# A change to a kernel

A Trainium2 kernel in raw Bass. Each change is traced through the code before it is run; then its result is given, and at the end why.

## The inputs

From the reference program:

~~~python
D_MODEL = 1024
BATCH = 1
SEQ = 256
DEPTH = 2
N_MEM = 256
D_FF = 2816
EPS = 1e-6
GLA_HEADS = 4
GLA_DK = D_MODEL // 2 // GLA_HEADS
GLA_DV = D_MODEL // GLA_HEADS
GLA_GATE_RANK = 16
GLA_GATE_TAU = 16.0
GLA_CHUNK = 64
MLA_HEADS = 8
MLA_Q_RANK = 384
MLA_KV_RANK = 256
MLA_NOPE = 128
MLA_ROPE = 64
MLA_DV = 128
ROPE_BASE = 10000.0
Q_BLOCK = 128
MEM_HEADS = 4
MEM_DH = 128
MEM_Q_WIDTH = MEM_HEADS * MEM_DH
MIX_WIDTH = D_MODEL + MEM_Q_WIDTH
GLA_WIDTHS = (GLA_HEADS * GLA_DK, GLA_HEADS * GLA_DK, GLA_HEADS * GLA_DV,
              GLA_GATE_RANK, GLA_HEADS * GLA_DV, MEM_Q_WIDTH)
GLA_IN = sum(GLA_WIDTHS)
GLA_SPLITS = tuple(int(c) for c in np.cumsum(GLA_WIDTHS)[:-1])
MLA_WIDTHS = (MLA_Q_RANK, MLA_KV_RANK, MLA_ROPE, MEM_Q_WIDTH)
MLA_IN = sum(MLA_WIDTHS)
MLA_SPLITS = tuple(int(c) for c in np.cumsum(MLA_WIDTHS)[:-1])
N_GLA = (DEPTH + 1) // 2
N_MLA = DEPTH // 2
HEAD_DIM = 64
N_TOK_HEADS = 12
N_KV_HEADS = 3
GQA_GROUP = N_TOK_HEADS // N_KV_HEADS
def setup_inputs(seed=0):
    out = dict(first_inputs(seed))
    for name, value in second_inputs(seed + 1).items():
        if name != "x":
            out[name + "_2"] = value
    return out
def setup_inputs(seed=0):
    import zlib
    import numpy as np
    out = dict(_drawn_inputs(seed))
    spreads = {}
    factors = {'ffn1_norm': 2.892,
     'ffn2_norm': 3.92,
     'mem_norm': 8.0,
     'memq_norm': 8.0,
     'memk_norm': 8.0,
     'gla_out_norm': 4.428,
     'mla_q_norm': 8.0,
     'mla_kv_norm': 7.179,
     'mla_qn_norm': 8.0,
     'mla_qr_norm': 8.0,
     'mla_kn_norm': 8.0,
     'mla_kr_norm': 8.0,
     'mem_norm_g_2': 6.487,
     'g_mix_post_2': 20.883,
     'attn_sink_2': 64.0,
     'qk_norm_g_2': 38.906,
     'g_ffn_pre_2': 10.334,
     'g_ffn_post_2': 22.27}
    for name, (base, spread) in spreads.items():
        noise = np.random.default_rng([zlib.crc32(name.encode()), seed]).standard_normal(out[name].shape)
        drawn = base * np.exp(spread * noise) if base else spread * noise
        out[name] = __import__('jax').numpy.asarray(drawn.astype(out[name].dtype))
    for name, factor in factors.items():
        out[name] = (out[name] * factor).astype(out[name].dtype)
    return out
~~~

## The kernel

This version passes the check below. Parts that the changes do not touch are left out, as marked.

~~~python
from contextlib import ExitStack
import numpy as np
import concourse.bass as bass
from concourse import mybir
ALU = mybir.AluOpType
ACT = mybir.ActivationFunctionType
F32 = mybir.dt.float32
F32R = mybir.dt.float32r
U32 = mybir.dt.uint32
AX_X = mybir.AxisListType.X
P = 128
S = 256
TT = S // P
# ... lines 14 to 19 left out
NB = 4
RAW, RING, LEAD = 3, 6, 3
GH, GDK, GDV, GC, GTAU, GRANK = 4, 128, 256, 64, 16.0, 16
MH, NOPE, ROPE, MDV, QR, KVR = 8, 128, 64, 128, 384, 256
XH, XD = 4, 128
CW = QR + KVR + ROPE
QH, KH, HD = 12, 3, 64
QW, KW, MW = QH * HD, KH * HD, 4 * HD
INW = QW + 2 * KW + MW
MASKED = -1e30
def rotation(pos, dims, theta):
    inv = (1.0 / theta ** (np.arange(0, dims, 2, dtype=np.float32) / np.float32(dims))).astype(np.float32)
    ang = pos.astype(np.float32)[:, None] * inv[None, :]
# ... lines 33 to 35 left out
def constants():
    pos = np.arange(S)
    q, k = pos[:, None], pos[None, :]
    cm, sm = rotation(pos, ROPE, 10000.0)
    ca, sa = rotation(pos, HD // 4, 500000.0)
    cr, sr = rotation(pos // 64, HD // 2, 10000.0)
    cc, sc = rotation(pos % 64, HD // 2, 10000.0)
    j, i = np.arange(P)[:, None] % GC, np.arange(GC)[None, :]
    parts = {
        "ident": np.eye(P),
        "causal": by_token(np.where(k <= q, 0.0, MASKED)),
        "band": by_token(np.where(np.abs(q - k) <= 128, 0.0, MASKED)),
        "carry": np.broadcast_to((pos % GC != 0)[None, :], (P, S)),
# ... lines 49 to 53 left out
    at, n = {}, 0
    for name, a in parts.items():
        at[name] = (n, n + a.shape[1])
        n += a.shape[1]
    return at, np.concatenate([np.asarray(a, np.float32) for a in parts.values()], 1)
# ... lines 59 to 62 left out
GAIN_AT = {}
# ... lines 64 to 68 left out
ROW_AT = {"qr": 0, "kr": 64, "qk": 128, "sink": 256}
ROW_W = 256 + QH
def statistics():
    s = []
    for i in range(2):
        s += [(f"mem{i}", "act", 2, D), (f"memk{i}", "dve", TT * XH, XD), (f"ffn1{i}", "act", 2, D),
              (f"mix{i}", "act", 2, D)]
        if i == 0:
            s += [("gla", "act", TT * GH, GDV), ("memq0", "dve", TT * XH, XD)]
        else:
            s += [("cq", "act", 2, QR), ("ckv", "act", 2, KVR), ("kr", "act", 2, ROPE),
                  ("qn", "dve", TT * MH, NOPE), ("qr", "dve", TT * MH, ROPE),
                  ("kn", "dve", TT * MH, NOPE), ("memq1", "dve", TT * XH, XD)]
        s += [(f"ffn2{i}", "act", 2, D)]
    s += [("mem2", "act", 2, D)]
    for b in range(2):
        s += [(f"pre{b}", "act", 2, D)]
        if b == 1:
            s += [("bqk", "dve", TT * (QH + KH), HD)]
        s += [(f"post{b}", "act", 2, D), (f"fpre{b}", "act", 2, D), (f"fpost{b}", "act", 2, D)]
    at, col, index = {}, 0, {"act": 0, "dve": 0}
    for n, (name, who, cols, mean) in enumerate(s):
        index[who] += 1
        at[name] = (n + 1, index[who], who, col, cols, mean)
        col += cols
    return at, col
STAT, STAT_W = statistics()
def model(s):
    for i in range(2):
# ... lines 98 to 105 left out
        s.out(12, "add")
# ... lines 107 to 116 left out
    def rows(self, m, per=1):
# ... lines 118 to 183 left out
def build(nc, units, x_in, mem_in, mem2_in, const_in, gain_in, row_in, alpha_in, post_in, out):
    NU = units.shape[0]
    with ExitStack() as ctx:
        def sb(name, shape, dt=F32):
            return ctx.enter_context(nc.sbuf_tensor(name, shape, dt))
        def sem(name):
            return ctx.enter_context(nc.semaphore(name))
        ps = ctx.enter_context(nc.psum_tensor("ps", [P, 8, 512], F32))
        ps_y = ps[:, 0:4, :].rearrange("p (t j) c -> p t (j c)", t=TT)
# ... lines 193 to 196 left out
        rows = sb("rows", [P, TT, D])
        junk = sb("junk", [P, D])
        act_hi = sb("act_hi", [P, 12, S], F32R)
        act_lo = sb("act_lo", [P, 12, S], F32R)
        sil = sb("sil", [P, 2, S])
        hid = sb("hid", [P, 2, S])
        hid_hi = sb("hid_hi", [P, 2, S], F32R)
        hid_lo = sb("hid_lo", [P, 2, S], F32R)
        arena = sb("arena", [P, 11264])
        prob = sb("prob", [P, NB, TT, S])
        probT = sb("probT", [P, 2, TT, S])
        kmT = sb("kmT", [P, 4, S])
        vm = sb("vm", [P, TT, 512])
        qm = sb("qm", [P, TT, 512])
        qmT = sb("qmT", [P, 4, S])
# ... lines 212 to 214 left out
        row = sb("row", [P, ROW_W])
        alpha = sb("alpha", [GRANK, 512])
        lowT = sb("lowT", [GRANK, S])
# ... lines 218 to 222 left out
        top = sb("top", [P, NB, TT])
        total = sb("total", [P, NB, TT])
        inv = sb("inv", [P, NB, TT])
        es = sb("es", [P, NB, TT])
        def c_(name):
            a, b = CONST_AT[name]
            return const[:, a:b]
        ident = c_("ident")
        def a_(at, n):
            return arena[:, at:at + n]
# ... lines 233 to 259 left out
        score_done = sem("score_done")
        top_ready = sem("top_ready")
        exp_done = sem("exp_done")
        prob_ready = sem("prob_ready")
        probT_done = sem("probT_done")
        probT_ready = sem("probT_ready")
        head_done = sem("head_done")
        head_hi = sem("head_hi")
        head_lo = sem("head_lo")
# ... lines 269 to 281 left out
        def arena3(at, t, n):
            return a_(at, t * n).rearrange("p (t n) -> p t n", t=t)
# ... lines 284 to 287 left out
        m_c = arena3(M_C, TT, CW)
        m_q = arena3(M_Q, TT, MH * (NOPE + ROPE))
        m_kv = arena3(M_Q, TT, MH * (NOPE + MDV))
        m_qnT, m_qrT, m_knT, m_krT = (arena3(M_QN, MH, S), arena3(M_QR, MH // 2, S), arena3(M_KN, MH, S),
                                      a_(M_KR, S))
        b_p, b_qT, b_kT = arena3(B_P, TT, INW), arena3(B_QT, QH // 2, S), arena3(B_KT, KH, S)
        b_kd = a_(B_KD, TT * KH * 2 * HD).rearrange("p (t k e d) -> p t k e d", t=TT, k=KH, e=2)
# ... lines 295 to 309 stand in the diff
                r, g = slice(64 * (h % 2), 64 * (h % 2) + 64), h // (QH // KH)
# ... lines 311 to 323 stand in the diff
            return [[src[:, t, k * width:(k + 1) * width] for t in range(TT)] for k in range(n)]
        @block.sync
        def _(sp):
            def load(u, slot, value=None):
                sp.dma_start(raw[:, slot, :], units[u]).then_inc(raw_landed[slot], 16)
            for u in range(RING):
                if u >= RAW:
# ... lines 331 to 343 left out
        def _(pool):
            nc.gpsimd.memset(minus_half[:], -0.5).then_inc(half_ready, 1)
            pool.wait_ge(half_ready, 1)
            class Stages:
                mems = posts = xs = 0
                done = set()
                def stats(self, *names):
                    for name in names:
                        n, index, who, col, cols, mean = STAT[name]
                        pool.wait_ge(ss_act if who == "act" else ss_dve, index)
                        nc.gpsimd.tensor_scalar(means[:, col:col + cols], sums[:, col:col + cols], 1.0 / mean, EPS,
                                                ALU.mult, ALU.add).then_inc(mean_ready, 1)
# ... lines 356 to 396 left out
        def _(act):
# ... lines 398 to 400 left out
            act.dma_start(row[:], row_in.partition_broadcast(P)).then_inc(params_landed, 16)
            act.dma_start(alpha[:], alpha_in).then_inc(params_landed, 16)
            class Stages:
                u = used = 0
                g = th = 0
                pd = xs = gu = hd = rs = jobs = mems = steps = 0
                junked = 0
                def step(self, ins):
                    ins.then_inc(act_step, 1)
                    self.steps += 1
                    act.wait_ge(act_step, self.steps)
# ... lines 412 to 424 left out
                def take_hi(self, gains, dst):
                    for pair in pairs(list(enumerate(gains))):
                        self.g += 1
                        act.wait_ge(turned, self.g)
                        for n, (k, col) in enumerate(pair):
                            src = ps[:, 6 + (self.g - 1) % 2, n * S:(n + 1) * S]
                            scale = 1.0 if col is None else gain[:, col:col + 1]
                            ins = nc.scalar.activation(act_hi[:, dst + k, :], src, ACT.Copy, scale=scale)
                        ins.then_inc(turn_hi, 1)
                def squares(self, name, src):
                    for t, s_ in enumerate(src):
                        n, col = STAT[name][1], STAT[name][3]
                        self.square(s_, sums[:, col + t:col + t + 1], t == len(src) - 1)
                def square(self, src, total_, last):
                    if self.junked:
                        act.wait_ge(junked, self.junked)
                    ins = nc.scalar.activation(junk[:, 0:src.shape[-1]], src, ACT.Square, accum_out=total_)
# ... lines 442 to 446 left out
                def norm(self, name, g, k, src=None):
                    if src is None:
                        src = x
# ... lines 450 to 453 left out
                    self.squares(name, [src[:, t, :] for t in range(TT)])
                    at = GAIN_AT[g] + k
                    self.take_hi(range(at, at + KD), 0)
# ... lines 457 to 478 left out
                def ffn(self, name, g, k, end):
                    self.norm(name, g, k)
                    def chunk(c, i, i2, base, used):
                        act.wait_ge(unit_used, i * RING + used)
                        nc.scalar.activation(sil[:, c % 2, :], ps[:, 4 + c % 2, 0:S], ACT.Silu).then_inc(sil_ready, 1)
                        act.wait_ge(hid_ready, base + 1 + i2)
# ... lines 485 to 519 left out
                def gla(self):
                    self.split(9)
                    self.projected(9)
                    nc.scalar.activation(a_(G_Q, 1024), ps[:, 0:2, :].rearrange("p a b -> p (a b)"), ACT.Copy,
                                         scale=GDK ** -0.5).then_inc(evac_act, 1)
                    act.wait_ge(gla_dve, 2)
                    self.step(nc.scalar.activation(a_(G_B, 1024), a_(G_A, 1024), ACT.Abs))
                    self.step(nc.scalar.activation(a_(G_B, 1024), a_(G_B, 1024), ACT.Exp, scale=-1.0))
# ... lines 528 to 531 left out
                    nc.scalar.activation(decay[:], last, ACT.Exp, scale=1 / GTAU)
                    for dst, src, sc in ((G_QI, G_A, 1), (G_KJ, G_A, -1), (G_QX, G_B, 1), (G_KD, G_C, 1)):
                        nc.scalar.activation(a_(dst, 1024), a_(src, 1024), ACT.Exp,
                                             scale=sc / GTAU).then_inc(gla_act, 1)
# ... lines 536 to 548 left out
                    at = GAIN_AT["gla_out_norm"]
                    self.take_hi([at + k % 2 for k in range(KD)], 0)
                def pd_dve(self):
                    return EVAC_DVE_GLA
                def mla(self):
# ... lines 554 to 558 left out
                    self.squares("kr", [m_c[:, t, QR + KVR:] for t in range(TT)])
                    self.project(4, [(0, 512, qm)], 512)
                    self.take_hi([GAIN_AT["mla_q_norm"] + k for k in range(3)]
                                 + [GAIN_AT["mla_kv_norm"] + k for k in range(2)], 0)
                    self.project(3, [(0, 1024, m_q[:, :, 0:1024])], 1024)
                    self.project(2, [(0, 512, m_q[:, :, 1024:1536])], 512)
                    self.g += 4 + 2 + 1
# ... lines 566 to 585 stand in the diff
                                       else prob[:, j % NB, t, :])
# ... lines 587 to 606 stand in the diff
        @block.vector
        def _(dve):
            V = nc.vector
            class Stages:
                u = used = g = th = ea = xs = gu = jobs = rr = steps = posts = 0
                def step(self, ins):
                    ins.then_inc(dve_step, 1)
                    self.steps += 1
                    dve.wait_ge(dve_step, self.steps)
# ... lines 616 to 627 left out
                def take_lo(self, gains, dst):
                    for pair in pairs(list(enumerate(gains))):
# ... lines 630 to 632 left out
                        for n, (k, col) in enumerate(pair):
                            src = ps[:, 6 + (self.g - 1) % 2, n * S:(n + 1) * S]
                            ins = V.scalar_tensor_tensor(out=act_lo[:, dst + k, :], in0=src,
                                                         scalar=gain[:, col:col + 1],
                                                         in1=act_hi[:, dst + k, :].bitcast(F32),
                                                         op0=ALU.mult, op1=ALU.subtract)
                        ins.then_inc(turn_taken, 1)
                def take(self, dsts):
                    for pair in pairs(dsts):
                        self.g += 1
                        dve.wait_ge(turned, self.g)
                        for n, (d, col) in enumerate(pair):
                            src = ps[:, 6 + (self.g - 1) % 2, n * S:(n + 1) * S]
                            if col is None:
                                ins = V.tensor_copy(d, src)
                            else:
                                ins = V.tensor_scalar(d, src, gain[:, col:col + 1], None, ALU.mult)
                        ins.then_inc(turn_taken, 1)
                def scaled(self, name, src):
                    n, _, _, col, _, _ = STAT[name]
                    dve.wait_ge(rstd_ready, n)
                    for t in range(TT):
                        V.tensor_scalar(rows[:, t, 0:src.shape[-1]], src[:, t, :], rstd[:, col + t:col + t + 1], None,
                                        ALU.mult).then_inc(rows_ready, 1)
                def norm(self, name, g, k, src=None):
                    self.scaled(name, x if src is None else src)
                    at = GAIN_AT[g] + k
                    self.take_lo(range(at, at + KD), 0)
# ... lines 661 to 667 left out
                def square_sums(self, name, src, heads, width, tmp):
                    n, _, _, col, cols, _ = STAT[name]
                    for t in range(TT):
                        d = tmp[:, t, 0:heads * width].rearrange("p (h w) -> p h w", h=heads)
                        self.step(V.tensor_tensor(d, src[:, t], src[:, t], ALU.mult))
                        ins = V.tensor_reduce(sums[:, col + t * heads:col + (t + 1) * heads], d, AX_X, ALU.add)
                    ins.then_inc(ss_dve, 1)
                def scale_heads(self, name, src, dst, heads, width):
                    n, _, _, col, cols, _ = STAT[name]
                    dve.wait_ge(rstd_ready, n)
                    for t in range(TT):
                        r = rstd[:, col + t * heads:col + (t + 1) * heads].unsqueeze(2).to_broadcast([P, heads, width])
                        ins = V.tensor_tensor(dst[:, t], src[:, t], r, ALU.mult)
                    return ins
                def memory(self, i):
# ... lines 683 to 688 left out
                    k4 = km.rearrange("p t (h d) -> p t h d", h=XH)
                    self.square_sums(f"memk{i}", k4, XH, XD, rows)
                    self.scale_heads(f"memk{i}", k4, k4, XH, XD).then_inc(rows_ready, 1)
                    self.take([(kmT[:, h, :], GAIN_AT["memk_norm"] + i) for h in range(XH)])
# ... lines 693 to 697 left out
                def ffn(self, name, g, k, end):
                    self.norm(name, g, k)
                    def hidden(c, i2, base):
                        dve.wait_ge(sil_ready, base + 1 + i2)
                        V.tensor_tensor(hid[:, c % 2, :], sil[:, c % 2, :], ps[:, 4 + c % 2, S:2 * S],
                                        ALU.mult).then_inc(hid_ready, 1)
                    def low(c, i2, base):
                        dve.wait_ge(hid_hi_ready, base + 1 + i2)
# ... lines 706 to 737 left out
                def end(self, end):
# ... lines 739 to 741 left out
                    if end.startswith(("post", "fpost")):
# ... lines 743 to 746 left out
                        for t in range(TT):
                            ins = V.scalar_tensor_tensor(out=rows[:, t, :], in0=ps_y[:, t, :],
                                                         scalar=rstd[:, col + t:col + t + 1], in1=gpost[:],
                                                         op0=ALU.mult, op1=ALU.mult)
                        ins.then_inc(evac_dve, 1)
                        self.ea_dve_wait()
                        ins = V.tensor_tensor(x[:], x[:], rows[:], ALU.add)
                    else:
                        ins = V.scalar_tensor_tensor(out=x[:], in0=ps_y, scalar=0.5 if end == "half" else 1.0,
                                                     in1=x[:], op0=ALU.mult, op1=ALU.add)
# ... lines 757 to 762 left out
                def ea_dve_wait(self):
                    self.step(V.nop() if False else V.memset(inv[:, 0, 0:1], 0.0))
# ... lines 765 to 768 left out
                def gla(self):
                    self.split(9)
                    self.projected(9)
                    V.tensor_copy(lowT[:], ps[0:GRANK, 4, 0:S]).then_inc(gla_dve, 1)
                    V.tensor_copy(a_(G_K, 1024), ps[:, 2:4, :].rearrange("p a b -> p (a b)")).then_inc(evac_dve, 1)
                    self.ea += 1
                    dve.wait_ge(gla_pe, 1)
                    at = GAIN_AT["gla_b_alpha"]
                    for h in range(GH):
                        ins = V.tensor_scalar(a_(G_A + h * S, S), ps[:, 4 + h // 2, (h % 2) * S:(h % 2 + 1) * S],
                                              gain[:, at + h:at + h + 1], None, ALU.add)
# ... lines 780 to 782 left out
                    self.step(V.scalar_tensor_tensor(out=a_(G_A, 1024), in0=a_(G_A, 1024), scalar=0.0,
                                                     in1=a_(G_B, 1024), op0=ALU.min, op1=ALU.subtract))
                    for h in range(GH):
                        ins = V.tensor_tensor_scan(a_(G_B + h * S, S), c_("carry"), a_(G_A + h * S, S), 0.0,
                                                   ALU.mult, ALU.add)
                    self.step(ins)
# ... lines 789 to 796 left out
                    for n, (dst, src) in enumerate(((G_QI, G_Q), (G_KJ, G_K), (G_QX, G_Q), (G_KD, G_K))):
                        dve.wait_ge(gla_act, 2 + n)
                        V.tensor_tensor(a_(dst, 1024), a_(dst, 1024), a_(src, 1024), ALU.mult).then_inc(gla_dve, 1)
# ... lines 800 to 803 left out
                    self.step(V.memset(a_(G_S, 512), 0.0))
                    dve.wait_ge(gla_pe, 2)
                    mask = c_("tril").bitcast(U32).unsqueeze(1).to_broadcast([P, 8, GC])
                    V.copy_predicated(a_(G_S, 512).rearrange("p (m i) -> p m i", i=GC), mask,
                                      ps[:, 5, :].rearrange("p (m i) -> p m i", i=GC)).then_inc(gla_dve, 1)
                    for t in range(TT):
                        self.g += 1
                        dve.wait_ge(turned, self.g)
                        V.tensor_copy(g_kdT[:, t].rearrange("p h d -> p (h d)"),
                                      ps[:, 6 + (self.g - 1) % 2, :]).then_inc(turn_taken, 1)
                    u4 = ps[:, 4:6, :].rearrange("p a (b v) -> p (a b) v", v=GDV)
                    for n in range(3):
                        dve.wait_ge(gla_pe, 3 + n)
                        for h in range(GH):
                            if n == 0:
                                ins = V.tensor_copy(g_state[:, h, 0, :], u4[:, h, :])
                            else:
                                ins = V.scalar_tensor_tensor(out=g_state[:, h, n, :], in0=g_state[:, h, n - 1, :],
                                                             scalar=decay[:, 4 * h + n:4 * h + n + 1],
                                                             in1=u4[:, h, :], op0=ALU.mult, op1=ALU.add)
# ... lines 824 to 830 left out
                    for t in range(TT):
                        for h in range(GH):
                            w = slice(h * GDV, (h + 1) * GDV)
                            ins = V.scalar_tensor_tensor(out=rows[:, t, w], in0=ps_y[:, t, w],
                                                         scalar=rstd[:, col + t * GH + h:col + t * GH + h + 1],
                                                         in1=g_r[:, t, w], op0=ALU.mult, op1=ALU.mult)
                        ins.then_inc(rows_ready, 1)
                    at = GAIN_AT["gla_out_norm"]
                    self.take_lo([at + k % 2 for k in range(KD)], 0)
                def memory_heads(self, i):
                    q4 = qm[:].rearrange("p t (h d) -> p t h d", h=XH)
# ... lines 842 to 848 stand in the diff
                    c_2, d_ = (rows[:, 1, k * 512:k * 512 + n].rearrange("p (h c) -> p h c", h=heads) for k in range(2))
                    cb, sb_ = (y.unsqueeze(1).to_broadcast([P, heads, half]) for y in (cos, sin))
                    V.tensor_tensor(a, v[:, :, 0, :], cb, ALU.mult)
                    V.tensor_tensor(b, v[:, :, 1, :], sb_, ALU.mult)
                    V.tensor_tensor(c_2, v[:, :, 0, :], sb_, ALU.mult)
                    self.step(V.tensor_tensor(d_, v[:, :, 1, :], cb, ALU.mult))
                    V.tensor_tensor(v[:, :, 0, :], a, b, ALU.subtract)
                    self.step(V.tensor_tensor(v[:, :, 1, :], c_2, d_, ALU.add))
                def mla(self):
                    self.project(8, [(0, CW, m_c)], CW)
                    self.project(4, [(0, 512, qm)], 512)
                    for name, a, b in (("cq", 0, QR), ("ckv", QR, QR + KVR)):
                        n, _, _, col, _, _ = STAT[name]
                        dve.wait_ge(rstd_ready, n)
                        for t in range(TT):
                            ins = V.tensor_scalar(rows[:, t, a:b], m_c[:, t, a:b], rstd[:, col + t:col + t + 1],
                                                  None, ALU.mult)
# ... lines 866 to 872 left out
                    qn, qr = q4[:, :, :, 0:NOPE], q4[:, :, :, NOPE:]
                    self.square_sums("qn", qn, MH, NOPE, rows)
                    self.square_sums("qr", qr, MH, ROPE, rows)
                    self.scale_heads("qn", qn, qn, MH, NOPE).then_inc(rows_ready, 1)
                    self.step(self.scale_heads("qr", qr, qr, MH, ROPE))
                    kr = m_c[:, :, QR + KVR:]
                    n, _, _, col, _, _ = STAT["kr"]
                    for t in range(TT):
                        g = row[:, ROW_AT["qr"]:ROW_AT["qr"] + ROPE].unsqueeze(1).to_broadcast([P, MH, ROPE])
                        V.tensor_tensor(qr[:, t], qr[:, t], g, ALU.mult)
                        self.step(V.scalar_tensor_tensor(out=kr[:, t], in0=kr[:, t],
                                                         scalar=rstd[:, col + t:col + t + 1],
                                                         in1=row[:, ROW_AT["kr"]:ROW_AT["kr"] + ROPE],
                                                         op0=ALU.mult, op1=ALU.mult))
                        cos, sin = (c_(k)[:, t * 32:(t + 1) * 32] for k in ("cos_m", "sin_m"))
# ... lines 888 to 892 left out
                        ins = V.tensor_copy(m_c[:, t, 512:640].rearrange("p (e w) -> p e w", e=2),
                                            kr[:, t].unsqueeze(1).to_broadcast([P, 2, ROPE]))
                    self.step(ins)
                    V.tensor_copy(m_c[:, 1, 0:512], rows[:, 1, 0:512]).then_inc(rows_ready, 1)
                    self.take([(m_qnT[:, h, :], GAIN_AT["mla_qn_norm"]) for h in range(MH)])
                    self.take([(m_qrT[:, h, :], None) for h in range(MH // 2)])
                    self.take([(m_krT, None)])
                    self.project(2, [(0, 1024, m_kv[:, :, 0:1024])], 1024)
                    self.project(2, [(0, 1024, m_kv[:, :, 1024:2048])], 1024)
                    dve.wait_ge(evac_act, self.ea)
                    kn = m_kv.rearrange("p t (h w) -> p t h w", h=MH)[:, :, :, 0:NOPE]
# ... lines 904 to 910 stand in the diff
                    dve.wait_ge(evac_act, self.ea)
                    H = QH + KH
                    qk = b_p[:, :, 0:H * HD].rearrange("p t (h w) -> p t h w", h=H)
                    if b == 1:
                        self.square_sums("bqk", qk, H, HD, rows)
                        self.step(self.scale_heads("bqk", qk, qk, H, HD))
                        for t in range(TT):
                            for h0, h1, at in ((0, QH, 0), (QH, H, HD)):
                                g = row[:, ROW_AT["qk"] + at:ROW_AT["qk"] + at + HD].unsqueeze(1)
                                ins = V.tensor_tensor(qk[:, t, h0:h1], qk[:, t, h0:h1],
                                                      g.to_broadcast([P, h1 - h0, HD]), ALU.mult)
                        self.step(ins)
                    for t in range(TT):
                        if b == 0:
                            w = HD // 8
                            self.rotate(qk[:, t, :, 0:2 * w].rearrange("p h (e c) -> p h e c", e=2), H, w,
                                        *(c_(k)[:, t * w:(t + 1) * w] for k in ("cos_a", "sin_a")))
                        else:
                            for s in range(2):
                                self.rotate(qk[:, t, :, 32 * s:32 * s + 32].rearrange("p h (e c) -> p h e c", e=2),
                                            H, 16, *(c_(k)[:, t * 32 + 16 * s:t * 32 + 16 * s + 16]
                                                     for k in ("cos_b", "sin_b")))
                    for t in range(TT):
                        ins = V.tensor_copy(b_kd[:, t], qk[:, t, QH:H].unsqueeze(2).to_broadcast([P, KH, 2, HD]))
                    ins.then_inc(rows_ready, 1)
# ... lines 936 to 947 stand in the diff
                                                          ALU.add))
                            self.step(V.reciprocal(inv[:, j % NB, :], total[:, j % NB, :]))
                            for t in range(TT):
# ... lines 951 to 978 stand in the diff
            model(Stages())
        @block.tensor
        def _(pe):
            T = nc.tensor
            class Stages:
                u = g = pd = ea = ed = xs = gu = jobs = rr = 0
# ... lines 985 to 996 left out
                def turn(self, tiles):
                    for pair in pairs(tiles):
# ... lines 999 to 1001 left out
                        for n, tile in enumerate(pair):
                            for t in range(TT):
                                at = n * S + t * P
                                ins = T.transpose(ps[:, 6 + (self.g - 1) % 2, at:at + P], tile[t], ident)
# ... lines 1006 to 1011 left out
                def norm(self, name, g, k, src=None):
                    self.ready_rows(2)
                    self.turn(turn_tiles(rows, KD))
                def project(self, n_kt, width, per=1, kt0=0):
# ... lines 1016 to 1018 left out
                    for k in range(n_kt):
# ... lines 1020 to 1023 left out
                        for t in range(TT):
                            tok = slice(t * P, (t + 1) * P)
                            hi, lo = act_hi[:, kt0 + k, tok], act_lo[:, kt0 + k, tok]
                            for a_part, w_part, s0, s1 in ((hi, whi, True, False), (hi, wlo, False, False),
                                                           (lo, whi, False, True)):
                                for j, (a, b) in enumerate(pieces):
                                    ins = T.matmul(ps[:, 2 * t + j, 0:b - a], a_part,
# ... lines 1031 to 1034 left out
                def memory(self, i):
# ... lines 1036 to 1041 left out
                    self.turn(turn_tiles(km, XH))
# ... lines 1043 to 1052 left out
                def ffn(self, name, g, k_, end):
# ... lines 1054 to 1056 left out
                    def columns(slot, out_, last_inc=None):
                        for k in range(KD):
                            w = slice(k * P, (k + 1) * P)
                            T.matmul(out_, whi[:, slot, w], act_hi[:, k, :], start=k == 0, stop=False)
                            T.matmul(out_, whi[:, slot, w], act_lo[:, k, :], start=False, stop=False)
                            ins = T.matmul(out_, wlo[:, slot, w], act_hi[:, k, :], start=False, stop=k == KD - 1)
                        return ins
                    def gate_up(c, slots, i, waits):
                        for n, slot in enumerate(slots):
                            pe.wait_ge(lo_ready, waits[n] + i * RING)
                            columns(slot, ps[:, 4 + c % 2, n * S:(n + 1) * S]).then_inc(unit_used, 1)
                    def down(c, slot, i, wait, base, first=False, last=False):
                        pe.wait_ge(hid_lo_ready, base + i * 2)
                        pe.wait_ge(lo_ready, wait + i * RING)
                        for t in range(TT):
                            tok = slice(t * P, (t + 1) * P)
                            for h_part, w_part, s0, s1 in ((hid_hi, whi, True, False), (hid_hi, wlo, False, False),
                                                           (hid_lo, whi, False, True)):
                                for j in range(2):
                                    ins = T.matmul(ps[:, 2 * t + j, :], h_part[:, c % 2, tok],
# ... lines 1077 to 1097 left out
                def out(self, n, end):
                    pe.wait_ge(head_lo, self.jobs)
                    self.project(n, 1024)
                    self.xs += 1
                    if end != "add":
                        self.ed += 1
                def gla(self):
                    self.banks_free()
                    self.all_taken()
                    for m in range(2 * GH + 1):
                        slot = self.unit()
                        out_ = ps[:, m // 2, (m % 2) * S:(m % 2 + 1) * S]
                        for k in range(KD):
                            w = slice(k * P, (k + 1) * P)
                            T.matmul(out_, whi[:, slot, w], act_hi[:, k, :], start=k == 0, stop=False)
                            T.matmul(out_, whi[:, slot, w], act_lo[:, k, :], start=False, stop=False)
                            ins = T.matmul(out_, wlo[:, slot, w], act_hi[:, k, :], start=False, stop=k == KD - 1)
# ... lines 1115 to 1117 left out
                    for h in range(GH):
                        ins = T.matmul(ps[:, 4 + h // 2, (h % 2) * S:(h % 2 + 1) * S], alpha[:, h * P:(h + 1) * P],
# ... lines 1120 to 1123 left out
                    qi, kj, qx, kd = (arena3(g, GH, S) for g in (G_QI, G_KJ, G_QX, G_KD))
                    pe.wait_ge(gla_dve, 5)
                    for h in range(GH):
                        for t in range(TT):
                            for e in range(2):
                                i0 = t * P + e * GC
                                at = (h * TT + t) * GC
                                ins = T.matmul(ps[e * GC:(e + 1) * GC, 5, at:at + GC], kj[:, h, i0:i0 + GC],
# ... lines 1132 to 1134 left out
                    for t in range(TT):
                        self.g += 1
                        pe.wait_ge(turn_taken, self.g - 2)
                        for h in range(GH):
                            ins = T.transpose(ps[:, 6 + (self.g - 1) % 2, h * P:(h + 1) * P],
# ... lines 1140 to 1143 left out
                    for n in range(3):
# ... lines 1145 to 1147 left out
                        for h in range(GH):
                            ins = T.matmul(ps[:, 4 + h // 2, (h % 2) * GDV:(h % 2 + 1) * GDV], g_kdT[rows_, t, h, :],
# ... lines 1150 to 1157 left out
                    for t in range(TT):
                        for h in range(GH):
                            for e in range(2):
# ... lines 1161 to 1163 left out
                                ins = T.matmul(o, g_sT[r, h, t, :], g_v[r, t, h * GDV:(h + 1) * GDV],
                                               start=True, stop=n == 0)
                                if n > 0:
                                    ins = T.matmul(o, qx[:, h, n * GC:(n + 1) * GC], g_state[:, h, n - 1, :],
                                                   start=False, stop=True)
                    ins.then_inc(gla_pe, 1)
                    self.ready_rows(2)
                    self.turn(turn_tiles(rows, KD))
# ... lines 1172 to 1178 stand in the diff
                    self.project(KD, 512, 2)
                    self.evacs(1, 1)
                    self.ready_rows(1)
                    self.turn(turn_tiles(rows, 5))
                    self.project(3, 1024)
                    self.evacs(1, 1)
                    self.project(3, 512, 2)
                    self.evacs(1, 1)
                    self.ready_rows(1)
                    self.turn([[m_q[:, t, h * 192:h * 192 + NOPE] for t in range(TT)] for h in range(MH)])
                    self.ready_rows(1)
                    self.turn(turn_tiles(m_c, 4))
                    self.turn([[m_c[:, t, 512:640] for t in range(TT)]])
                    self.project(2, 1024, kt0=3)
                    self.evacs(1, 1)
                    self.project(2, 1024, kt0=3)
# ... lines 1195 to 1201 stand in the diff
                    self.project(KD, INW - 1024, 2)
                    self.evacs(1, 1)
                    self.ready_rows(1)
                    self.turn(turn_tiles(b_p, QH // 2))
# ... lines 1206 to 1217 stand in the diff
                                pe.wait_ge(exp_done, base + j - NB + 1)
                            for t in range(TT):
                                for m, (q, k) in enumerate(job["parts"]):
# ... lines 1221 to 1228 stand in the diff
                            for k in range(TT):
                                for t in range(TT):
# ... lines 1231 to 1244 stand in the diff
            model(Stages())
XS = 10
EVAC_DVE_GLA = 5
EVAC_DVE_C = 7
EVAC_ACT_GLA = 2
def kernel(**inputs):
    import concourse.bacc as _bacc
# ... lines 1252 to 1257 left out
    for name, cols in GAINS:
        gains.append(w[name].reshape(cols, P).T)
    const = constants()[1]
    rows = np.concatenate([w["mla_qr_norm"].ravel(), w["mla_kr_norm"].ravel(), w["qk_norm_g_2"].ravel(),
                           w["attn_sink_2"].ravel()])[None]
# ... lines 1263 to 1276 left out
    return np.ascontiguousarray(got.transpose(1, 0, 2)).reshape(1, S, D)
~~~

## The check

Each version is built for the chip and then run in the instruction-level simulator with its race detector on. The run must end, and the outputs must be finite and agree with the reference within bounds. A version can fail by a data race, a semaphore race, a deadlock, NaN or inf, wrong values, a read of memory that it has not written, or a refusal by the build. The simulator fills memory that was never written with NaN and refuses most reads of bytes that still belong to an earlier tile.

## Change 1, to the kernel above

~~~diff
--- before.py
+++ after.py
@@ -295,15 +295,16 @@
         mem_rows, km = arena3(A_MEM, TT, D), arena3(A_KM, TT, 512)
         def memory_jobs(i):
             return [dict(parts=[(qmT[:, h, :], kmT[:, h, :])], v=[vm[:, t, h * XD:(h + 1) * XD] for t in range(TT)],
-                         rows=(0, XD), kt=8 + h, mask=None, sink=None) for h in range(XH)], XD ** -0.5
+                         rows=(0, XD), kt=8 + h, mask=None, sink=None, scale=XD ** -0.5) for h in range(XH)]
         def mla_jobs():
             jobs = []
             for h in range(MH):
                 r = slice(64 * (h % 2), 64 * (h % 2) + 64)
                 v = [m_kv[:, t, h * 256 + NOPE:(h + 1) * 256] for t in range(TT)]
                 jobs.append(dict(parts=[(m_qnT[:, h, :], m_knT[:, h, :]), (m_qrT[r, h // 2, :], m_krT[r, :])],
-                                 v=v, rows=(0, MDV), kt=h, mask=c_("causal"), sink=None))
-            return jobs, (NOPE + ROPE) ** -0.5
+                                 v=v, rows=(0, MDV), kt=h, mask=c_("causal"), sink=None,
+                                 scale=(NOPE + ROPE) ** -0.5))
+            return jobs
         def gqa_jobs(b):
             jobs = []
             for h in range(QH):
@@ -311,13 +312,17 @@
                 v = [b_p[:, t, QW + KW + g * HD:QW + KW + (g + 1) * HD] for t in range(TT)]
                 jobs.append(dict(parts=[(b_qT[r, h // 2, :], b_kT[r, g, :])], v=v, rows=(r.start, HD), kt=h // 2,
                                  mask=c_("band") if b == 0 else None,
-                                 sink=row[:, ROW_AT["sink"] + h:ROW_AT["sink"] + h + 1] if b == 0 else None))
+                                 sink=row[:, ROW_AT["sink"] + h:ROW_AT["sink"] + h + 1] if b == 0 else None,
+                                 scale=HD ** -0.5))
             for h in range(4):
                 r = slice(64 * (h % 2), 64 * (h % 2) + 64)
                 v = [vm[:, t, b * 256 + h * HD:b * 256 + (h + 1) * HD] for t in range(TT)]
                 jobs.append(dict(parts=[(qmT[r, h // 2, :], kmT[r, 2 * b + h // 2, :])], v=v, rows=(r.start, HD),
-                                 kt=QH // 2 + h // 2, mask=None, sink=None))
-            return jobs, HD ** -0.5
+                                 kt=QH // 2 + h // 2, mask=None, sink=None, scale=HD ** -0.5))
+            return jobs
+        def head_out(j, a, m):
+            at = (j // 2 % 2) * S
+            return ps[a:a + m, 6 + j % 2, at:at + S]
         def pairs(tiles):
             return [tiles[n:n + 2] for n in range(0, len(tiles), 2)]
         def turn_tiles(src, n, width=P):
@@ -566,20 +571,20 @@
                     self.project(2, [(0, 1024, m_kv[:, :, 0:1024])], 1024)
                     self.project(2, [(0, 1024, m_kv[:, :, 1024:2048])], 1024)
                     self.g += 4
-                    self.attention(*mla_jobs())
+                    self.attention(mla_jobs())
                 def memory_heads(self, i):
                     self.g += 2
-                    self.attention(*memory_jobs(i))
+                    self.attention(memory_jobs(i))
                 def gqa(self, b):
                     self.project(8, [(0, 1024, b_p[:, :, 0:1024])], 1024)
                     self.project(4, [(0, INW - 1024, b_p[:, :, 1024:INW])], INW - 1024)
                     self.g += 3 + 2 + 1
-                    self.attention(*gqa_jobs(b))
-                def attention(self, jobs, scale):
+                    self.attention(gqa_jobs(b))
+                def attention(self, jobs):
                     n, base = len(jobs), self.jobs
-                    for s in range(n + 3):
-                        if s < n:
-                            j, job = s, jobs[s]
+                    for s in range(n + 5):
+                        if 1 <= s <= n:
+                            j, job = s - 1, jobs[s - 1]
                             act.wait_ge(top_ready, base + j + 1)
                             for t in range(TT):
                                 src = (ps[:, j % NB, t * S:(t + 1) * S] if job["mask"] is None
@@ -587,20 +592,20 @@
                                 if job["sink"] is not None:
                                     nc.scalar.activation(es[:, j % NB, t:t + 1], job["sink"], ACT.Exp,
                                                          bias=top[:, j % NB, t:t + 1])
-                                ins = nc.scalar.activation(prob[:, j % NB, t, :], src, ACT.Exp, scale=scale,
+                                ins = nc.scalar.activation(prob[:, j % NB, t, :], src, ACT.Exp, scale=job["scale"],
                                                            bias=top[:, j % NB, t:t + 1],
                                                            accum_out=total[:, j % NB, t:t + 1])
                             ins.then_inc(exp_done, 1)
-                        if 2 <= s < n + 2:
-                            j = s - 2
+                        if 4 <= s < n + 4:
+                            j = s - 4
                             act.wait_ge(probT_done, base + j + 1)
                             nc.scalar.activation(probT[:, j % 2, :, :].rearrange("p k q -> p (k q)"),
                                                  ps[:, 4 + j % 2, :], ACT.Copy).then_inc(probT_ready, 1)
-                        if s >= 3:
-                            j, job = s - 3, jobs[s - 3]
+                        if s >= 5:
+                            j, job = s - 5, jobs[s - 5]
                             a, m = job["rows"]
                             act.wait_ge(head_done, base + j + 1)
-                            nc.scalar.activation(act_hi[a:a + m, job["kt"], :], ps[a:a + m, 6 + j % 2, 0:S],
+                            nc.scalar.activation(act_hi[a:a + m, job["kt"], :], head_out(j, a, m),
                                                  ACT.Copy).then_inc(head_hi, 1)
                     self.jobs += n
             model(Stages())
@@ -842,7 +847,7 @@
                     self.square_sums(f"memq{i}", q4, XH, XD, rows)
                     self.scale_heads(f"memq{i}", q4, q4, XH, XD).then_inc(rows_ready, 1)
                     self.take([(qmT[:, h, :], GAIN_AT["memq_norm"] + i) for h in range(XH)])
-                    self.attention(*memory_jobs(i))
+                    self.attention(memory_jobs(i))
                 def rotate(self, v, heads, half, cos, sin):
                     n = heads * half
                     a, b = (rows[:, 0, k * 512:k * 512 + n].rearrange("p (h c) -> p h c", h=heads) for k in range(2))
@@ -904,7 +909,7 @@
                     self.square_sums("kn", kn, MH, NOPE, rows)
                     self.scale_heads("kn", kn, kn, MH, NOPE).then_inc(rows_ready, 1)
                     self.take([(m_knT[:, h, :], GAIN_AT["mla_kn_norm"]) for h in range(MH)])
-                    self.attention(*mla_jobs())
+                    self.attention(mla_jobs())
                 def gqa(self, b):
                     self.project(8, [(0, 1024, b_p[:, :, 0:1024])], 1024)
                     self.project(4, [(0, INW - 1024, b_p[:, :, 1024:INW])], INW - 1024)
@@ -936,12 +941,31 @@
                     self.take([(b_qT[:, k, :], None) for k in range(QH // 2)])
                     self.take([(b_kT[:, k, :], None) for k in range(KH)])
                     self.take([(qmT[:, k, :], None) for k in range(2)])
-                    self.attention(*gqa_jobs(b))
-                def attention(self, jobs, scale):
+                    self.attention(gqa_jobs(b))
+                def attention(self, jobs):
                     n, base = len(jobs), self.jobs
-                    for s in range(n + 3):
-                        if 1 <= s <= n:
-                            j, job = s - 1, jobs[s - 1]
+                    for s in range(n + 6):
+                        if s < n:
+                            j, job = s, jobs[s]
+                            dve.wait_ge(score_done, base + j + 1)
+                            src = ps[:, j % NB, :].rearrange("p (t k) -> p t k", t=TT)
+                            if job["mask"] is not None:
+                                if j >= NB:
+                                    dve.wait_ge(probT_done, base + j - NB + 1)
+                                mask = job["mask"].rearrange("p (t k) -> p t k", t=TT)
+                                self.step(V.tensor_tensor(prob[:, j % NB], src, mask, ALU.add))
+                                src = prob[:, j % NB]
+                            self.step(V.tensor_reduce(inv[:, j % NB, :], src, AX_X, ALU.max))
+                            if job["sink"] is None:
+                                V.tensor_scalar(top[:, j % NB, :], inv[:, j % NB, :], -job["scale"], None,
+                                                ALU.mult).then_inc(top_ready, 1)
+                            else:
+                                self.step(V.tensor_scalar(inv[:, j % NB, :], inv[:, j % NB, :], job["scale"], job["sink"],
+                                                          ALU.mult, ALU.max))
+                                V.tensor_scalar(top[:, j % NB, :], inv[:, j % NB, :], -1.0, None,
+                                                ALU.mult).then_inc(top_ready, 1)
+                        if 2 <= s < n + 2:
+                            j, job = s - 2, jobs[s - 2]
                             dve.wait_ge(exp_done, base + j + 1)
                             if job["sink"] is not None:
                                 self.step(V.tensor_tensor(total[:, j % NB, :], total[:, j % NB, :], es[:, j % NB, :],
@@ -951,28 +975,11 @@
                                 ins = V.tensor_scalar(prob[:, j % NB, t, :], prob[:, j % NB, t, :],
                                                       inv[:, j % NB, t:t + 1], None, ALU.mult)
                             ins.then_inc(prob_ready, 1)
-                        if s < n:
-                            j, job = s, jobs[s]
-                            dve.wait_ge(score_done, base + j + 1)
-                            src = ps[:, j % NB, :].rearrange("p (t k) -> p t k", t=TT)
-                            if job["mask"] is not None:
-                                mask = job["mask"].rearrange("p (t k) -> p t k", t=TT)
-                                self.step(V.tensor_tensor(prob[:, j % NB], src, mask, ALU.add))
-                                src = prob[:, j % NB]
-                            self.step(V.tensor_reduce(inv[:, j % NB, :], src, AX_X, ALU.max))
-                            if job["sink"] is None:
-                                V.tensor_scalar(top[:, j % NB, :], inv[:, j % NB, :], -scale, None,
-                                                ALU.mult).then_inc(top_ready, 1)
-                            else:
-                                self.step(V.tensor_scalar(inv[:, j % NB, :], inv[:, j % NB, :], scale, job["sink"],
-                                                          ALU.mult, ALU.max))
-                                V.tensor_scalar(top[:, j % NB, :], inv[:, j % NB, :], -1.0, None,
-                                                ALU.mult).then_inc(top_ready, 1)
-                        if s >= 3:
-                            j, job = s - 3, jobs[s - 3]
+                        if s >= 6:
+                            j, job = s - 6, jobs[s - 6]
                             a, m = job["rows"]
                             dve.wait_ge(head_hi, base + j + 1)
-                            V.tensor_tensor(act_lo[a:a + m, job["kt"], :], ps[a:a + m, 6 + j % 2, 0:S],
+                            V.tensor_tensor(act_lo[a:a + m, job["kt"], :], head_out(j, a, m),
                                             act_hi[a:a + m, job["kt"], :].bitcast(F32),
                                             ALU.subtract).then_inc(head_lo, 1)
                     self.jobs += n
@@ -1172,7 +1179,7 @@
                 def memory_heads(self, i):
                     self.ready_rows(1)
                     self.turn(turn_tiles(qm, XH))
-                    self.attention(*memory_jobs(i))
+                    self.attention(memory_jobs(i))
                 def mla(self):
                     self.project(KD, CW)
                     self.evacs(1, 1)
@@ -1195,7 +1202,7 @@
                     self.evacs(1, 1)
                     self.ready_rows(1)
                     self.turn([[m_kv[:, t, h * 256:h * 256 + NOPE] for t in range(TT)] for h in range(MH)])
-                    self.attention(*mla_jobs())
+                    self.attention(mla_jobs())
                 def gqa(self, b):
                     self.project(KD, 1024)
                     self.evacs(1, 1)
@@ -1206,12 +1213,12 @@
                     self.turn([[b_kd[:, t, k].rearrange("p e d -> p (e d)") for t in range(TT)] for k in range(KH)])
                     self.turn([[b_p[:, t, QW + 2 * KW + k * P:QW + 2 * KW + (k + 1) * P] for t in range(TT)]
                                for k in range(2)])
-                    self.attention(*gqa_jobs(b))
-                def attention(self, jobs, scale):
+                    self.attention(gqa_jobs(b))
+                def attention(self, jobs):
                     n, base = len(jobs), self.jobs
                     self.banks_free()
                     self.all_taken()
-                    for s in range(n + 3):
+                    for s in range(n + 4):
                         if s < n:
                             j, job = s, jobs[s]
                             if j >= NB:
@@ -1221,8 +1228,8 @@
                                     ins = T.matmul(ps[:, j % NB, t * S:(t + 1) * S], q[:, t * P:(t + 1) * P], k,
                                                    start=m == 0, stop=m == len(job["parts"]) - 1)
                             ins.then_inc(score_done, 1)
-                        if 2 <= s < n + 2:
-                            j = s - 2
+                        if 3 <= s < n + 3:
+                            j = s - 3
                             pe.wait_ge(prob_ready, base + j + 1)
                             if j >= 2:
                                 pe.wait_ge(probT_ready, base + j - 1)
@@ -1231,14 +1238,14 @@
                                     ins = T.transpose(ps[:, 4 + j % 2, k * S + t * P:k * S + (t + 1) * P],
                                                       prob[:, j % NB, t, k * P:(k + 1) * P], ident)
                             ins.then_inc(probT_done, 1)
-                        if s >= 3:
-                            j, job = s - 3, jobs[s - 3]
+                        if s >= 4:
+                            j, job = s - 4, jobs[s - 4]
                             pe.wait_ge(probT_ready, base + j + 1)
-                            if j >= 2:
-                                pe.wait_ge(head_lo, base + j - 1)
+                            if j >= 4:
+                                pe.wait_ge(head_lo, base + j - 3)
                             a, m = job["rows"]
                             for k in range(TT):
-                                ins = T.matmul(ps[a:a + m, 6 + j % 2, 0:S], job["v"][k], probT[:, j % 2, k, :],
+                                ins = T.matmul(head_out(j, a, m), job["v"][k], probT[:, j % 2, k, :],
                                                start=k == 0, stop=k == TT - 1)
                             ins.then_inc(head_done, 1)
                     self.jobs += n
~~~

### Trace

1. The hunks in order.
- `memory_jobs`, `mla_jobs`, `gqa_jobs`: `scale` moves into each job dict with the same values.
- New `head_out(j, a, m)`: `ps[a:a+m, 6 + j % 2, at:at+S]` with `at = (j // 2 % 2) * S`. Four slots lie in banks 6 and 7.
- ACT `attention`: exp of j at s=j+1, `probT` copy at s=j+4, `act_hi` copy at s=j+5; loop `n + 5`.
- DVE callers: argument change only.
- DVE `attention`: max of j at s=j, now first in the trip, with a new `probT_done` wait; normalise at s=j+2; `act_lo` at s=j+6; loop `n + 6`.
- PE callers: argument change only.
- PE `attention`: scores at s=j, transposes at s=j+3, head matmul at s=j+4; the `head_lo` wait becomes `base + j - 3` for j>=4; loop `n + 4`.

2. Loop bounds and scales. ACT runs s to n+4, so its last stage covers j=n-1. DVE runs s to n+5 and PE to n+3; both last stages also end at j=n-1. Every semaphore counted from `base` gains n per call, and `base` stays consistent. The three scale values match the old return values.

3. Is there a cycle of waits? Name the stages: PE S(j), T(j), H(j); ACT E(j), C(j), Hi(j); DVE M(j), N(j), Lo(j). Each is placed at (trip, position in trip).
- PE trip s: S(s) needs E(s-4) (ACT trip s-3). T(s-3) needs N(s-3) (DVE trip s-1) and C(s-5) (ACT trip s-1). H(s-4) needs C(s-4) (ACT trip s, second stage) and Lo(s-8) (DVE trip s-2).
- ACT trip s: E(s-1) needs M(s-1) (DVE trip s-1). C(s-4) needs T(s-4) (PE trip s-1). Hi(s-5) needs H(s-5) (PE trip s-1).
- DVE trip s: M(s) needs S(s) (PE trip s, first stage) and T(s-4) (PE trip s-1). N(s-2) needs E(s-2) (ACT trip s-1). Lo(s-6) needs Hi(s-6) (ACT trip s-1).
ACT trip s depends only on earlier trips. PE trip s depends on ACT trip s and earlier trips, and DVE trip s on PE trip s. The order ACT, PE, DVE per trip meets every wait, so no cycle exists.

4. The head slots by hand. j=0: bank 6, columns 0:256. j=1: bank 7, 0:256. j=2: bank 6, 256:512. j=3: bank 7, 256:512. j=4: bank 6, 0:256 again. The same bytes return at j+4, and `pe.wait_ge(head_lo, base + j - 3)` at j=4 asks for `base + 1`, which is Lo(0). Lo(0) follows Hi(0) through `head_hi`. Reuse of the same bytes is ordered.

5. Is the same bank shared while another engine reads it? H(j) and Lo(j-2) use bank `6 + j % 2`, in different column halves. The old wait `head_lo >= base + j - 1` ordered H(j) after Lo(j-2); it is removed. Take the first call, `mla` or `memory_heads`, where `rows=(0, 128)`, so every quadrant is touched.
- H(2) at PE trip 6 writes bank 6, 256:512. With j=2 < 4 it has one wait: `probT_ready >= base + 3`, that is C(2).
- C(2) stands in ACT trip 6. Hi(0) stands in ACT trip 5, ahead of it. The Trainium skill, "PSUM — Partial Sum Buffer", states that the ScalarE queue is strict FIFO, so C(2) starts after Hi(0); that pair is probably covered.
- Lo(0) stands in DVE trip 6 and reads bank 6, 0:256, after `head_hi >= base + 1`.
- What has PE seen of DVE before H(2)? T(3) in PE trip 6 waits `prob_ready >= base + 4`, N(3), DVE trip 5. C(2) follows E(5) in ACT trip 6, which waits for M(5), also DVE trip 5. Nothing from DVE trip 6 precedes H(2), so Lo(0) is not ordered before it.
- The other direction: Lo(0) waits on Hi(0), which waits on H(0). Earlier in DVE trip 6, for n=8, M(6) waits for S(6), first in PE trip 6, and T(2); N(4) waits for E(4), ACT trip 5. H(2) is last in PE trip 6 and is not covered. For n=4, trip 6 has neither M nor N, and the latest PE event seen is H(0).
H(2) writing bank 6 and Lo(0) reading bank 6 have no order either way. The Trainium skill, "PSUM — Partial Sum Buffer", states that two engines on one bank and quadrant collide even at disjoint columns, and that guards must go by bank. For `gqa`, j and j-2 share parity, so `rows` start at the same 64 partitions and the quadrants coincide too. The pattern recurs for every j>=2: at j=7, H(7) waits only for Lo(3) while Lo(5) reads bank 7.

6. Hi(j) on ACT against Lo(j-2) on DVE, both reading one bank. Hi(2) at ACT trip 7 waits for H(2). E(6) in that trip needs M(6), which precedes Lo(0) in DVE trip 6. Lo(0) is therefore unordered with Hi(2) as well, a read against a read on bank 6, which the same page counts as a collision.

7. Written-bits. H(2) with `start=True` clears the bits of bank 6, not the data. H(0)'s group is finished by then, since matmuls complete in program order; Lo(0) reads intact data. Values stay right.

8. `prob` slot reuse, NB=4. With a mask, M(j) writes `prob[:, j % 4]` after `probT_done >= base + j - 3`, T(j-4): closed by the new wait. Without a mask E(j) writes the slot. E(4), ACT trip 5, follows C(0) in ACT trip 4, which sat behind `probT_done >= base + 1`, so T(0) has finished reading. Closed by that wait.

9. `inv`, `top`, `total`, `es`. M(4) overwrites `inv[:, 0]` in DVE trip 4; N(0) read it in trip 2, and S(4) behind which M(4) waits follows T(0), which waited for N(0). `top[:, 0]` is rewritten after S(4), which waited for `exp_done` E(0). E(4) rewrites `total[:, 0]` after M(4), hence after N(0). All four are ordered.

10. Score banks 0 to 3: S(4) waits for E(0), which follows M(0). Banks 4 and 5: T(j) waits for C(j-2) as before. `probT[:, j % 2]`: C(j) waits for T(j), PE trip j+3; H(j-2) stands in PE trip j+2, earlier in matmul order, so its read is finished. No gap appears here.

11. Across calls, the first H of a call has no `head_lo` wait, as before; `banks_free` and `all_taken` are left out. Inside `attention`, banks 6 and 7 columns 256:512 are read only after H writes them.

12. Weighing. No deadlock, count error or value error was found, and reuse of identical bytes is ordered. The remaining fault is the PE write to one half of bank 6 or 7 while DVE reads the other half on the same quadrants, with no semaphore between them, present in every attention call from j=2 on. The check counts a PSUM bank conflict as a data race, so the forecast is a race reported at H(2) against Lo(0) in the first attention call.

Verdict before the run: it fails with a data race (chance of passing: 10 in 100).

### Result

The version failed with a data race.

~~~text
PsumBankConflict: PSUM bank conflict (core 0): PE WRITE(ps) and the earlier DVE READ(ps) both use PSUM bank 6, partitions 0-31, and nothing orders them: the earlier instruction is DVE instruction #276 and engine PE is only synchronized with DVE instructions through #275.
Prior Instruction I-2327 : DVE TensorTensor wait:S[head_hi]>=1 out=[dt.float32r@act_lo_set+2048:[[3072, 128], [1, 256]]] in=[dt.float32@ps_set+3072:[[4096, 128], [1, 256]], dt.float32@act_hi_set+2048:[[3072, 128], [1, 256]]] op=AluOpType.subtract  update:S[head_lo]++1
Current Instruction I-5087 :  PE Matmult wait:S[probT_ready]>=3 out=[dt.float32@ps_set+3328:[[4096, 128], [1, 256]]] in=[dt.float32@probT_set:[[1024, 128], [1, 256]], dt.float32@vm_set+256:[[1024, 128], [1, 128]]] start_tensor_calc=True stop_tensor_calc=False tile_size=(128, 128) tile_position=(0, 0) 
~~~

## Trying a fix

Step 5 found this. DVE `head_hi>=1` at `ps_set+3072` is Lo(0); PE `probT_ready>=3` at 3328 is H(2), bank 6's other half. The loosened `head_lo` wait set it off. Restoring distance two before H also orders step 6's pair, Hi(2) and Lo(0).

~~~diff
--- before.py
+++ after.py
@@ -1242,6 +1242,6 @@
                             j, job = s - 4, jobs[s - 4]
                             pe.wait_ge(probT_ready, base + j + 1)
-                            if j >= 4:
-                                pe.wait_ge(head_lo, base + j - 3)
+                            if j >= 2:
+                                pe.wait_ge(head_lo, base + j - 1)
                             a, m = job["rows"]
                             for k in range(TT):
~~~

H(j) now follows Lo(j-2), the last reader of its bank, and Hi(j) follows H(j). The new risk is a deadlock: H(j), last in PE trip j+4, needs DVE trip j+4, which needs only the score stage of that PE trip, ACT trip j+3 and earlier work. No cycle forms. Counts are unchanged, and slots in `prob`, `probT` and banks 0 to 5 stay guarded. A hidden fault in left-out lines remains possible. Chance of passing: 90 in 100.

The patched version passed the check.

The run confirms that the restored wait orders each head matmul after the subtract two jobs earlier; the patched version was not run on a chip. It is a cure, adding no more order than the shared bank needs. It gives up overlap: a head matmul can no longer run ahead of that subtract, so the column halves in `head_out` buy nothing, and returning them to `0:S` would be tidier. Loop depths stay as changed.

## Why change 1 failed

The rule comes from the Trainium skill, "PSUM — Partial Sum Buffer": two engines on one bank and quadrant collide even at disjoint columns. On a chip an overlap raises `PSUM_COLLISION` and the reader mostly gets wrong data. Before the change, the PE wait for `head_lo` at job j-2, for j>=2, guarded the whole bank.

The trace in hindsight. Step 5 decided it, and its conclusion holds. In steps 5 and 6 the waits through E(5), M(5), E(6) and M(6) do not exist in a call of four jobs; in the call that raced, n=4, PE's latest view of DVE comes from T(3) waiting for N(3), and the conclusions stand. The result settles step 5's open choice "`mla` or `memory_heads`": the `vm` operand and `head_hi>=1` show `memory_heads`, base 0. Step 5's "probably covered" pair, Hi(0) against H(2), is ordered in the patched version through `head_hi` and `head_lo` too. Step 6's pair, Hi(2) against Lo(0), is not in the message; in the patched version Hi(2) waits for H(2), which waits for Lo(0). Step 11 rested on the left-out `banks_free` and `all_taken`.

To carry over. When a change packs several outputs into column halves of one PSUM bank and loosens the writer's wait to the distance at which the same bytes return, check the wait against the last other-engine access to that bank and quadrant, here job j-2 rather than j-4.
